# A change to a kernel

A Trainium2 kernel in raw Bass. Each change is traced through the code before it is run; then its result is given, and at the end why.

## The inputs

From the reference program:

~~~python
D_MODEL = 1024
BATCH = 1
SEQ = 256
DEPTH = 2
HEAD_DIM = 64
GDN_WIDTH = 3 * D_MODEL // 8
CONV_WIDTH = D_MODEL // 4
FOX_WIDTH = D_MODEL - GDN_WIDTH - CONV_WIDTH
MIX_WIDTH = GDN_WIDTH + CONV_WIDTH + FOX_WIDTH
GDN_HEADS = GDN_WIDTH // HEAD_DIM
FOX_HEADS = FOX_WIDTH // HEAD_DIM
GDN_SHORT_CONV = 4
GDN_CHUNK = 64
CONV_KERNEL = 31
FOX_BLOCK = 128
FFN_DENSE = ((8 * D_MODEL // 3 + 127) // 128) * 128
N_EXPERTS = 8
TOP_K = 2
FFN_EXPERT = 7 * D_MODEL // 2
MOE_BLOCK = 128
N_DENSE = (DEPTH + 1) // 2
N_MOE = DEPTH // 2
DEEPNORM_ALPHA = (2 * DEPTH) ** 0.25
DEEPNORM_BETA = (8 * DEPTH) ** -0.25
LN_EPS = 1e-5
NORM_EPS = 1e-6
IN_SIZES = (GDN_WIDTH, GDN_WIDTH, GDN_WIDTH, GDN_HEADS, GDN_HEADS, GDN_WIDTH,
            2 * CONV_WIDTH,
            FOX_WIDTH, FOX_WIDTH, FOX_WIDTH, FOX_HEADS)
IN_COLS = sum(IN_SIZES)
GRID_W = 64
CTX_LEN = 256
N_MIXERS = 4
Q_BLOCK = 128
ROPE_BASE = 10000.0
EPS = 1e-6
NEG_INF = -1e30
GQA_HEADS = 16
GQA_KV_HEADS = 4
def setup_inputs(seed=0):
    out = dict(first_inputs(seed))
    for name, value in second_inputs(seed + 1).items():
        if name != "x":
            out[name + "_2"] = value
    return out
def setup_inputs(seed=0):
    import zlib
    import numpy as np
    out = dict(_drawn_inputs(seed))
    spreads = {}
    factors = {'mix_scale': 3.266,
     'gdn_norm_w': 4.116,
     'cnv_dw_b': 5.077,
     'cnv_ln_g': 4.997,
     'cnv_ln_b': 8.0,
     'norm1_g_2': 8.0,
     'norm2_g_2': 6.481,
     'ffn_conv_b_2': 7.099,
     'gqa_q_norm_g_2': 8.0,
     'gqa_k_norm_g_2': 8.0,
     'mla_q_norm_g_2': 8.0,
     'mla_kv_norm_g_2': 8.0,
     'final_norm_g_2': 2.787}
    for name, (base, spread) in spreads.items():
        noise = np.random.default_rng([zlib.crc32(name.encode()), seed]).standard_normal(out[name].shape)
        drawn = base * np.exp(spread * noise) if base else spread * noise
        out[name] = jnp.asarray(drawn.astype(out[name].dtype))
    for name, factor in factors.items():
        out[name] = (out[name] * factor).astype(out[name].dtype)
    return out
~~~

## The kernel

This version passes the check below. Parts that the changes do not touch are left out, as marked.

~~~python
from contextlib import ExitStack
import numpy as np
import concourse.bass as bass
from concourse import mybir
P = 128
F32 = mybir.dt.float32
ALU = mybir.AluOpType
ACT = mybir.ActivationFunctionType
AX = mybir.AxisListType.X
D = 1024
T = 256
TT = T // P
KD = D // P
H1 = 6
HD = 64
# ... lines 16 to 18 left out
KF = F1 // P
# ... lines 20 to 26 left out
SLOT = 16
RING = 6
NBANK = 4
STAGES_A = [("in0", 25, 8), ("out0", 8, 8), ("up0", 2 * KF, 8), ("down0", 8, KF), ("in1", 25, 8), ("out1", 8, 8)]
# ... lines 31 to 37 left out
CK = 4
MOE_SLOTS = (2 * KE * KD + KD * KE) // SLOT
NDVE = 10
# ... lines 41 to 64 stand in the diff
    for n, ph in enumerate(ups):
# ... lines 66 to 84 left out
    at, out = 0, {}
# ... lines 86 to 104 left out
def build(nc, ws_a, ws_moe, ws_b, xT, ctxT, cT, pvec, prow, wsmall, wrouter, cst_d, out):
    with ExitStack() as ctx:
        sems = {}
        def sem(name):
            if name not in sems:
                sems[name] = ctx.enter_context(nc.semaphore(name))
            return sems[name]
        def sb(name, shape, dtype=F32):
            return ctx.enter_context(nc.sbuf_tensor(name, shape, dtype))
        ring = sb("ring", [P, RING * SLOT * P])
        X = sb("X_sb", [P, 2, KD, T])
        Y = sb("Y", [P, 2, KD, T])
        MIX = sb("MIX", [P, 2, KD, T])
        arena = sb("arena", [P, 22272])
        cst = sb("cst_sb", [P, NCST])
        pv = sb("pv", [P, NPV])
        pr = sb("pr", [P, 2, 24])
# ... lines 122 to 128 stand in the diff
        P1f = P1[:, :, :].rearrange("p b c -> p (b c)")
        def arena_at(at, n):
            return arena[:, at:at + n]
        def c_(name, n=P):
            return cst[:, CST[name]:CST[name] + n]
        def v_(name, j=0, n=1):
            return pv[:, PV[name] + j:PV[name] + j + n]
        Yf = Y[:, :, :, :].rearrange("p s k t -> p (s k t)")
        Xf = X[:, :, :, :].rearrange("p s k t -> p (s k t)")
        Mf = MIX[:, :, :, :].rearrange("p s k t -> p (s k t)")
        x1, y1, mix1 = X[:, 1], Y[:, 1], MIX[:, 1]
# ... lines 140 to 145 left out
        cacc = Xf[:, 600:600 + 2 * T].rearrange("p (m t) -> p m t", m=2)
        foxvf = Xf[:, 1200:1200 + 768].rearrange("p (m t) -> p m t", m=3)
        qkvs = arena_at(0, 2304).rearrange("p (m t) -> p m t", m=9)
        tok = arena_at(2304, 2304)
        csq = Yf[:, 3168:3680].rearrange("p (m t) -> p m t", m=2)
# ... lines 151 to 156 left out
        def bd(j):
            return arena_at(13056 + G * HD * j, G * HD)
# ... lines 159 to 170 left out
        P1v = P1[:, :, 0:384].rearrange("p (i h) c -> p i h c", h=2)
# ... lines 172 to 184 left out
        ss = small[:, 288:312]
# ... lines 186 to 190 left out
        stat = small[:, 512:544]
        gs = rt[:, 0:16].rearrange("p (k c) -> p k c", c=2)
        picks = rt[:, 128:144].rearrange("p (t e) -> p t e", t=TT)
        dest = rt[:, 144:148].rearrange("p (j t) -> p j t", j=2)
        gate = rt[:, 148:152].rearrange("p (j t) -> p j t", j=2)
# ... lines 196 to 199 left out
        over = route[:, 64:120].rearrange("p (e k) -> p e k", e=NE)
# ... lines 201 to 210 stand in the diff
        PB = arena_at(16896, 3072).rearrange("p (b c) -> p b c", b=6)
        PTB = arena_at(19968, 2048).rearrange("p (b c) -> p b c", b=4)
        HN = arena_at(0, 4096).rearrange("p (s k t) -> p s k t", s=2, k=KD)
# ... lines 214 to 252 left out
        ln_eps, rms_eps = stat[:, 20:21], stat[:, 21:22]
# ... lines 254 to 259 left out
            def take(self, name, n=1):
                self.taken[name] = self.taken.get(name, 0) + n
                self.eng.wait_ge(sem(name), self.taken[name])
            def link(self, ins, name=None):
                s = sem(name) if name else self.own
                self.made[s.name] = self.made.get(s.name, 0) + 1
                ins.then_inc(s, 1)
                self.eng.wait_ge(s, self.made[s.name])
        def tile_ready(eng, i):
            eng.wait_ge(sem("tile_done"), i + 1)
# ... lines 270 to 273 left out
        def wait_out(eng, i):
            eng.wait_ge(sem(f"evacuated{i % NBANK}"), i // NBANK + 1)
# ... lines 276 to 296 left out
        def bc(ap, shape):
            return ap.to_broadcast(shape)
        block = ctx.enter_context(nc.Block())
        @block.sync
# ... lines 301 to 310 stand in the diff
            sp.dma_start(pr[:, :, :], prow).then_inc(sem("rows_in"), 16)
# ... lines 312 to 319 stand in the diff
                part, i = PHASES[ph]
                if c == 1:
                    sp.wait_ge(sem("x_even"), 12)
                    sp.wait_ge(sem("x_odd"), 12)
# ... lines 324 to 326 left out
                for h in range(2):
                    if i < PK:
                        src = ws_up[up_index(ph), h, :, :, st * CK * P:(st + 1) * CK * P]
                    else:
# ... lines 331 to 349 stand in the diff
            sp.wait_ge(sem("stored"), 16 * TT)
        @block.tensor
        def _(pe):
            C = Count(pe, "pe_own")
            def weights(n):
                pe.wait_ge(sem(f"weights{n % RING}"), 16 * (n // RING + 1))
            def blockap(n, j):
                at = (n % RING) * SLOT * P + j * P
                return ring[:, at:at + P]
            def linear_part(name, m, k, rhs, n, at, upto, ready=None):
                i = TILE[name] + m
                if at == 0 and i >= NBANK:
                    pe.wait_ge(sem(f"evacuated{i % NBANK}"), i // NBANK)
                for kk in range(at, upto):
                    b = m * k + kk
                    s = SLOT0[name] + b // SLOT
                    if b % SLOT == 0:
                        weights(s)
                    if ready:
                        ready(kk)
                    ins = nc.tensor.matmul(bank(i, n), blockap(s, b % SLOT), rhs(kk),
                                           start=kk == 0, stop=kk == k - 1)
                if upto == k:
                    ins.then_inc(sem("tile_done"), 1)
# ... lines 374 to 380 left out
                    ins = nc.tensor.matmul(out_ap, c_("ones") if lhs is None else lhs, rhs(kk),
                                           start=kk == 0, stop=kk == k - 1)
# ... lines 383 to 386 left out
                ins = nc.tensor.matmul(P1[:, 0, 0:T], c_("ones"), y[:, k, :], start=k == 0, stop=k == KD - 1)
                if k == KD - 1:
                    ins.then_inc(sem("ln_mean"), 1)
# ... lines 390 to 393 left out
                    ins = nc.tensor.matmul(P1[:, 1, 0:T], c_("ones"), SQN[:, k * T:(k + 1) * T], start=k == 0, stop=k == KD - 1)
                ins.then_inc(sem("ln_var"), 1)
# ... lines 396 to 406 left out
                ins = nc.tensor.matmul(P1[:, 0, 0:n], c_("ones"), SQH[:, k, 0:n], start=k == 0, stop=k == KD - 1)
# ... lines 408 to 460 left out
            for l in range(2):
                for t in range(TT):
                    for k in range(KD):
                        if l and t == 0:
                            x_wait(k)
                        ins = nc.tensor.matmul(P1[:, 0, 32 * t:32 * t + 18], x1[:, k, t * P:(t + 1) * P], wsm[:, l, k, :],
                                               start=k == 0, stop=k == KD - 1)
# ... lines 468 to 475 stand in the diff
                        ins = nc.tensor.transpose(P1[:, 2 * i + j // 3, j % 3 * P:(j % 3 + 1) * P],
                                                  qkvs[:, m, j % 2 * P:(j % 2 + 1) * P], c_("ident"))
# ... lines 478 to 490 left out
                def chunks(lhs, rhs, i, h):
                    for r in range(6):
                        g = 2 * r + h
                        for c in (0, HD):
                            ins = nc.tensor.matmul(P1[c:c + HD, 2 * i + h, r * HD:(r + 1) * HD],
# ... lines 496 to 501 stand in the diff
                    nc.tensor.matmul(P1[:, 3, j * G:(j + 1) * G], c_(mname), gst, start=True, stop=True)
# ... lines 503 to 510 left out
                nc.tensor.matmul(P1[:, 3, 6:12], c_("ones"), lft[:, 0], start=False, stop=True)
                for j in range(3):
                    ins = nc.tensor.matmul(P1[:, j, :], c_("ones"), foxA[:, j * 512:(j + 1) * 512], start=True, stop=True)
# ... lines 514 to 542 left out
                tiles_in(17, 18)
# ... lines 544 to 565 stand in the diff
                    for i in range(2):
                        c = i * HD
                        ins = nc.tensor.matmul(P1[r:r + HD, i, g // 2 * HD:(g // 2 + 1) * HD], kbe[c:c + HD, g],
# ... lines 569 to 578 stand in the diff
                    for hp in range(3):
# ... lines 580 to 584 left out
                    for hp in range(3):
                        ins = nc.tensor.matmul(P1[c:c + HD, 1, hp * P:(hp + 1) * P], FM[:, 3, hp * 2 + t, c:c + HD],
# ... lines 587 to 593 stand in the diff
                            hp, tg, par = g // 4, (g // 2) % 2, g % 2
                            if tg == t:
# ... lines 596 to 626 stand in the diff
                          lambda h, j: foxV[:, j, h * HD:(h + 1) * HD], foxP, foxPT)
                linear_normed(f"out{l}", KD, lambda k: mix1[:, k, :])
                if l == 0:
                    linear("up0", 2 * KF, KD, lambda k: x1[:, k, :], T, ready=x_wait)
                    linear_normed("down0", KF, lambda k: HID[:, k * T:(k + 1) * T],
                                  ready=lambda k: wait_out(pe, TILE["up0"] + 2 * k + 1))
                else:
# ... lines 634 to 641 left out
                    nc.tensor.matmul(P1[:, 2, 0:P], c_("ones"), c_("tri"), start=True, stop=True).then_inc(sem("ramp"), 1)
# ... lines 643 to 650 left out
                    nc.tensor.matmul(P1[:, 1, 8:16], c_("ones"), picks[:, 0], start=False, stop=True)
                    nc.tensor.matmul(P1[:, 1, 16:24], c_("ones"), picks[:, 0], start=True, stop=False)
                    nc.tensor.matmul(P1[:, 1, 16:24], c_("ones"), picks[:, 1], start=False, stop=True)\
# ... lines 654 to 739 left out
# ... lines 740 to 771 stand in the diff
                if l == 0:
# ... lines 773 to 776 left out
                    def head_rot(m):
                        C.take("head_normed")
                        src = Q2[:, 1, m] if m < 8 else K2[:, 1, m - 8]
# ... lines 780 to 790 left out
                    wait_out(pe, TILE["gin"] + 13)
# ... lines 792 to 795 left out
                            ins = nc.tensor.transpose(P1f[:, i * P:(i + 1) * P], VF2[:, m, t * P:(t + 1) * P], c_("ident"))
                    ins.then_inc(sem("v_flipped"), 1)
# ... lines 798 to 861 left out
        def _(act):
# ... lines 863 to 867 left out
            def attention(pairs, src, pb, ptb):
                n = len(pairs)
                for p in range(n + 2):
                    if p < n:
                        w = pairs[p][2] * P
                        for u in (2 * p, 2 * p + 1):
                            A.take("row_max")
                            a.activation(pb[:, u % 6, 0:w], src(u, w), ACT.Exp, bias=stat[:, u % 4:u % 4 + 1],
                                         accum_out=stat[:, 4 + u % 4:5 + u % 4]).then_inc(sem("exps"), 1)
# ... lines 877 to 885 left out
            def root(ap):
# ... lines 887 to 893 stand in the diff
                    a.activation(SQN[:, 2 * j * T:2 * (j + 1) * T], y[:, 2 * j:2 * j + 2].rearrange("p k t -> p (k t)"),
                                 ACT.Square).then_inc(sem("ln_sq"), 1)
                warm(ACT.Sqrt)
                A.take("ln_var")
                a.activation(rstd[:, 0:T], P1[:, 1, 0:T], ACT.Sqrt, bias=ln_eps, scale=1.0 / D).then_inc(sem("ln_std"), 1)
                for k in range(0, KD, 2):
                    A.take("ln_scaled")
                    a.activation(x1[:, k], y[:, k], ACT.Identity, bias=v_(b, k), scale=neg_gain[g][:, k:k + 1])\
                        .then_inc(sem("x_even"), 1)
            def squares(name, segs):
# ... lines 904 to 909 stand in the diff
                A.take("rms_sum")
                n = segs * T
                a.activation(rstd[:, 0:n], P1[:, 0, 0:n], ACT.Sqrt, bias=rms_eps, scale=1.0 / D).then_inc(sem("rms_std"), 1)
# ... lines 913 to 919 stand in the diff
                def conv_in(m):
                    tile_ready(act, base + m)
                    tile_out(a.activation(cpre[:, m, 3:3 + T], bank(base + m, T), ACT.Copy), base + m)
                def side_in(m):
                    i = base + m
                    tile_ready(act, i)
                    if m < 11:
                        tile_out(a.activation(upad[:, m - 9, CONVK - 1:], bank(i, T), ACT.Copy), i)
                    elif m < 13:
                        tile_out(a.activation(cacc[:, m - 11, :], bank(i, T), ACT.Sigmoid), i)
                    elif m < 16:
                        tile_out(a.activation(gateS[:, (m - 13) * T:(m - 12) * T], bank(i, T), ACT.Silu), i)
                    else:
                        k, mm = (m - 16) // 3, (m - 16) % 3
                        dst = (foxq, foxk, foxvf)[k][:, mm, :]
                        tile_out(a.activation(dst, bank(i, T), ACT.Copy, scale=0.125 if k == 0 else 1.0), i)
                def qkv_silu(k):
                    A.take("conv_qkv")
                    a.activation(qkvs[:, 3 * k:3 * k + 3], qkvs[:, 3 * k:3 * k + 3], ACT.Silu).then_inc(sem("qkv_act"), 1)
# ... lines 939 to 949 left out
                a.activation(smn[:, :, 6:12], smz[:, :, 6:12], ACT.Exp, scale=-1.0).then_inc(sem("exp_gates"), 1)
                A.take("one_plus")
# ... lines 952 to 957 stand in the diff
# ... lines 958 to 965 left out
                a.activation(decT, decT, ACT.Exp).then_inc(sem("decay_exp"), 1)
# ... lines 967 to 980 left out
                a.activation(ss, ss, ACT.Sqrt, bias=rms_eps).then_inc(sem("ss_std"), 1)
# ... lines 982 to 990 left out
                side_in(16)
                read_fm(3, 1)
# ... lines 993 to 1031 stand in the diff
                    for m in range(KF):
                        i = TILE["up0"] + 2 * m
# ... lines 1034 to 1037 left out
                else:
                    A.take("top_diff")
                    a.activation(rt[:, 64:66], rt[:, 64:66], ACT.Exp).then_inc(sem("top_exp"), 1)
# ... lines 1041 to 1059 left out
                    for c in range(NCH):
# ... lines 1061 to 1065 left out
                        for kk in range(CK):
# ... lines 1067 to 1074 left out
                            for j, e in enumerate(mine):
                                act.reg_mov(at, act.to_reg(e))
                                e = act.snap(at, min_val=0, max_val=1024 * (NE - 1))
                                src = mring[c % 2][:, bass.ds(e, 1024)].rearrange("p (h k c) -> p h k c", h=2, k=CK)[:, :, kk]
# ... lines 1079 to 1082 left out
                    for j in range(3):
                        act.wait_ge(sem("hidden_flipped"), 2 * PK * NPART + j + 1)
                        a.activation(SELT[:, 2 * j:2 * j + 2].rearrange("p g t -> p (g t)"), P1[:, 2 + j % 2, :], ACT.Copy)\
# ... lines 1086 to 1102 stand in the diff
                        i = TILE["gin"] + m
                        tile_ready(act, i)
                        if m < 12:
# ... lines 1106 to 1109 left out
                            a.activation(SQ[:, m % 2, :], RAW[:, m % 2, :], ACT.Square).then_inc(sem("head_sq"), 1)
# ... lines 1111 to 1184 left out
        def _(dve):
# ... lines 1186 to 1208 left out
                    L(v.tensor_scalar(x1[:, k], y[:, k], neg_gain[g][:, k:k + 1], v_(b, k), ALU.mult, ALU.add), "x_odd")
# ... lines 1210 to 1234 left out
                                              ALU.mult), "probs")
# ... lines 1236 to 1241 stand in the diff
                                    cst[c:c + HD, CST[name]:CST[name] + n * P].rearrange("p (m c) -> p m c", c=P)[:, :, c:c + HD]))
# ... lines 1243 to 1245 left out
            for l in range(2):
# ... lines 1247 to 1296 left out
                    L(v.tensor_reduce(ss[:, 12 * k:12 * k + 12], g3(sqv), AX, ALU.add), "ss_sum" if k else None)
# ... lines 1298 to 1349 left out
                for h in range(2):
# ... lines 1351 to 1356 stand in the diff
                            V.take("inv_step")
# ... lines 1358 to 1360 left out
                    if lev < 4:
# ... lines 1362 to 1367 stand in the diff
                    L(v.tensor_scalar(gateS[:, m * T:(m + 1) * T], gateS[:, m * T:(m + 1) * T], v_(f"mix{l}", m), None,
# ... lines 1369 to 1372 left out
                V.take("u_ready", 2)
# ... lines 1374 to 1382 stand in the diff
                                      ALU.subtract), "v_new")
                    V.take("qs")
                    if n < 3:
# ... lines 1386 to 1390 left out
                        for par in range(2):
                            r = par * HD
# ... lines 1393 to 1401 stand in the diff
                    L(v.tensor_tensor(O1[:, h::2], O1[:, h::2], P1h(0, h), ALU.add))
                L(v.tensor_tensor(U, O1, O1, ALU.mult))
                L(v.tensor_reduce(ss[:, 0:12], U, AX, ALU.add), "ss_sum")
# ... lines 1405 to 1410 stand in the diff
                                             P1[:, h, 0:384], v_(f"gnorm{l}"), gateS[:, 384 * h:384 * h + 384],
# ... lines 1412 to 1425 left out
                for m in range(KD - NBANK, KD):
                    wait_out(dve, TILE[f"out{l}"] + m)
# ... lines 1428 to 1440 left out
                else:
# ... lines 1442 to 1477 left out
                    L(v.tensor_tensor_scan(pref, c_("ones", NE), nblk, 0.0, ALU.mult, ALU.add))
# ... lines 1479 to 1547 left out
                    for k in range(KD):
# ... lines 1549 to 1555 stand in the diff
            def inverse(n):
                V.take("rms_std")
                L(v.reciprocal(rstd[:, 0:n], rstd[:, 0:n]))
            def scaled(segs, shift):
                if segs == 2:
# ... lines 1561 to 1576 stand in the diff
                for m in range(KD):
                    i = TILE[name] + m
# ... lines 1579 to 1601 stand in the diff
                    L(v.tensor_scalar(gq8, v_("gqg"), HD ** -0.5, None, ALU.mult))
# ... lines 1603 to 1711 left out
    for dim, name, heads, at in ((64, "64", 2, 0), (32, "96", 1, 64)):
# ... lines 1713 to 1740 left out
    ws_a = np.concatenate([
        tiles(win[0], in_cols, KD), tiles(z["w_out"][0], full, KD), up_pair(z["ffn_w1"][0], z["ffn_w3"][0], KF),
        tiles(z["ffn_w2"][0], full, KF), tiles(win[1], in_cols, KD), tiles(z["w_out"][1], full, KD)])
# ... lines 1744 to 1753 left out
    uq = z["mla_w_uq_2"][0]
# ... lines 1755 to 1757 left out
    ada = [tiles(z["ada_w_2"][l], [m * P for m in range(48)], KD) for l in range(2)]
    ws_b = np.concatenate(
        [ada[0], tiles(gq, full + kdup + [1280, 1408], KD), tiles(z["gqa_w_out_2"][0], full, KD)] + ffn(0)
        + [ada[1], tiles(mi, [0, P, 2 * P, 384, 512, rope_cols], KD), tiles(uq, uq_cols, 3),
           tiles(z["mla_w_ukv_2"][0], [m * P for m in range(16)], 2), tiles(z["mla_w_out_2"][0], full, KD)] + ffn(1))
# ... lines 1763 to 1803 left out
~~~

## The check

Each version is built for the chip and then run in the instruction-level simulator with its race detector on. The run must end, and the outputs must be finite and agree with the reference within bounds. A version can fail by a data race, a semaphore race, a deadlock, NaN or inf, wrong values, a read of memory that it has not written, or a refusal by the build. The simulator fills memory that was never written with NaN and refuses most reads of bytes that still belong to an earlier tile.

## Change 1, to the kernel above

~~~diff
--- before.py
+++ after.py
@@ -41,24 +41,36 @@
 STAGES_B = [("ada0", 24, SLOT), ("gin", 14, 8), ("gout", 8, 8), ("fup0", 2 * KF, 8), ("fdown0", 8, KF),
             ("ada1", 24, SLOT), ("min", 6, 8), ("uq", 16, 3), ("ukv", 16, 2), ("mout", 8, 8),
             ("fup1", 2 * KF, 8), ("fdown1", 8, KF)]
+ORDER = ["in0", "ada0", "out0", "up0", "down0", "in1", "ada1", "out1", "moe",
+         "gin", "gout", "fup0", "fdown0", "min", "uq", "ukv", "mout", "fup1", "fdown1"]
 def plan():
-    tile, slot = {}, {}
-    t = s = 0
-    last = []
-    for group in (STAGES_A, None, STAGES_B):
-        if group is None:
-            slot["moe"] = s
+    size, source = {}, {}
+    for array, group in (("a", STAGES_A), ("b", STAGES_B)):
+        at = 0
+        for name, n, k in group:
+            size[name] = n, k
+            source[name] = array, at
+            at += -(-n * k // SLOT)
+        source[array] = at
+    tile, slot, src, free = {}, {}, [], []
+    t = done = 0
+    for name in ORDER:
+        slot[name] = len(src)
+        if name == "moe":
             continue
-        for name, n, k in group:
-            tile[name], slot[name] = t, s
-            slots = -(-n * k // SLOT)
-            last += [t + min(n * k - 1, SLOT * j + SLOT - 1) // k for j in range(slots)]
+        n, k = size[name]
+        array, at = source[name]
+        slots = -(-n * k // SLOT)
+        src += [(array, at + j) for j in range(slots)]
+        if name.startswith("ada"):
+            free += [("ada_done", done + j // 3 + 1) for j in range(slots)]
+            done += slots // 3
+        else:
+            tile[name] = t
+            free += [("tile_done", t + min(n * k - 1, SLOT * j + SLOT - 1) // k + 1) for j in range(slots)]
             t += n
-            s += slots
-    return tile, slot, last
-TILE, SLOT0, LAST_TILE = plan()
-N_A = SLOT0["moe"]
-N_B = len(LAST_TILE) - N_A
+    return tile, slot, src, free, source["a"], source["b"]
+TILE, SLOT0, SOURCE, FREE, N_A, N_B = plan()
 def moe_phases():
     ups = [(part, i) for part in range(NPART) for i in range(PK)]
     out = []
@@ -122,7 +134,7 @@
         wsm = sb("wsm", [P, 2, KD, 18])
         wrt = sb("wrt", [P, KD, NE])
         cvec = sb("cvec", [P, KD, 2])
-        mod = sb("mod", [P, 48, 2])
+        mod = sb("mod", [P, 2, 48, 2])
         small = sb("small", [P, 640])
         P0 = ctx.enter_context(nc.psum_tensor("P0", [P, NBANK, 512], F32))
         P1 = ctx.enter_context(nc.psum_tensor("P1", [P, NBANK, 512], F32))
@@ -201,10 +213,10 @@
         past = route[:, 120:240].rearrange("p (b e) -> p b e", b=NDYN)
         owner = route[:, 240:255]
         state = sb("state", [P, 3, P])
-        csil = state[:, 0:2, :].rearrange("p a (b c) -> p (a b) c", c=32)
-        ADR = arena_at(12288, 2048).rearrange("p (b c) -> p b c", b=NBANK)
+        csil = Mf[:, 1536:1792].rearrange("p (k c) -> p k c", c=32)
+        ADR = arena_at(3584, 1024).rearrange("p (b c) -> p b c", b=2)
         rstd = sb("rstd", [P, 512])
-        foxV = bd(8).rearrange("p (t c) -> p t c", t=TT)
+        foxV = arena_at(11520, 768).rearrange("p (t c) -> p t c", t=TT)
         SC = arena_at(0, 1024).rearrange("p (b c) -> p b c", b=4)
         foxP = arena_at(1024, 1536).rearrange("p (b c) -> p b c", b=6)
         foxPT = arena_at(2560, 1024).rearrange("p (b c) -> p b c", b=4)
@@ -301,10 +313,12 @@
         def _(sp):
             def slot_dma(pos, src):
                 return sp.dma_start(ring[:, pos * SLOT * P:(pos + 1) * SLOT * P], src)
-            def stream(n, src, i):
+            def stream(n):
                 if n >= RING:
-                    sp.wait_ge(sem("tile_done"), LAST_TILE[n - RING] + 1)
-                slot_dma(n % RING, src[i]).then_inc(sem(f"weights{n % RING}"), 16)
+                    name, count = FREE[n - RING]
+                    sp.wait_ge(sem(name), count)
+                array, i = SOURCE[n]
+                slot_dma(n % RING, (ws_a if array == "a" else ws_b)[i]).then_inc(sem(f"weights{n % RING}"), 16)
             sp.dma_start(X[:, 1], xT).then_inc(sem("x_in"), 16)
             sp.dma_start(cst[:, :], cst_d).then_inc(sem("consts_in"), 16)
             sp.dma_start(pv[:, :], pvec).then_inc(sem("params_in"), 16)
@@ -312,8 +326,8 @@
             sp.dma_start(wsm[:, :, :, :], wsmall).then_inc(sem("small_in"), 16)
             sp.dma_start(wrt[:, :, :], wrouter).then_inc(sem("router_in"), 16)
             sp.dma_start(cvec[:, :, :], cT).then_inc(sem("c_in"), 16)
-            for n in range(N_A):
-                stream(n, ws_a, n)
+            for n in range(SLOT0["moe"]):
+                stream(n)
             sp.wait_ge(sem("tile_done"), TILE["out1"] + 8)
             for c in range(NCH):
                 ph, st = CHUNKS[c]
@@ -331,19 +345,19 @@
                         t = (2 * (i - PK) + h) * KE + PK * part
                         src = ws_dn[2 * KE * KD // SLOT + t // SLOT, :, :, t % SLOT * P:(t % SLOT + CK) * P]
                     sp.dma_start(to[:, :, h], src).then_inc(sem(f"moe_w{c % 2}"), 16)
-            for i in range(N_B):
-                n = N_A + i
+            for n in range(SLOT0["moe"], len(SOURCE)):
+                i = n - SLOT0["moe"]
                 if i < RING:
                     if n % RING < 4:
                         chunk_over(sp, NCH - 2)
                     else:
                         unit_over(sp, (CK * NCH - 1) // 3 * 3)
-                    slot_dma(n % RING, ws_b[i]).then_inc(sem(f"weights{n % RING}"), 16)
+                    slot_dma(n % RING, ws_b[SOURCE[n][1]]).then_inc(sem(f"weights{n % RING}"), 16)
                     if i == RING - 1:
                         sp.wait_ge(sem("combined"), KD)
                         sp.dma_start(X[:, 0], ctxT).then_inc(sem("ctx_in"), 16)
                 else:
-                    stream(n, ws_b, i)
+                    stream(n)
             for t in range(TT):
                 sp.wait_ge(sem("out_ready"), t + 1)
                 sp.dma_start(out[t * P:(t + 1) * P, :], Yf[:, t * D:(t + 1) * D]).then_inc(sem("stored"), 16)
@@ -468,8 +482,6 @@
                 ins.then_inc(sem("gates_raw"), 1)
                 def tiles_in(a, b):
                     linear(f"in{l}", b - a, KD, lambda k: x1[:, k, :], T, first=a)
-                def part_in(m, at, upto):
-                    linear_part(f"in{l}", m, KD, lambda k: x1[:, k, :], T, at, upto)
                 def flip_tok(k, i):
                     for j in range(6):
                         m = 3 * k + j // 2
@@ -496,6 +508,25 @@
                                                    lhs[c:c + HD, g], cident[c:c + HD] if rhs is None else rhs[c:c + HD, g],
                                                    start=True, stop=True)
                     return ins
+                def ada(g, at, upto):
+                    s = SLOT0[f"ada{l}"] + 3 * g
+                    if at == 0:
+                        for j in range(3):
+                            weights(s + j)
+                    for k in range(at, upto):
+                        for j in range(3):
+                            pos = (s + j) % RING * SLOT * P
+                            w = ring[:, pos:pos + SLOT * P].rearrange("p (m k c) -> p m k c", m=2, k=KD)[:, :, k]
+                            ins = nc.tensor.matmul(P0[32 * j:32 * j + 32, g // 2, 256 * (g % 2):256 * (g % 2) + 256],
+                                                   csil[:, k, :], w, start=k == 0, stop=k == KD - 1)
+                    if upto == KD:
+                        ins.then_inc(sem("ada_done"), 1)
+                def ada_flip(b):
+                    C.take("ada_rows")
+                    for q in range(4):
+                        ins = nc.tensor.transpose(P0[:, b, 96 * q:96 * q + 96], ADR[0:96, b % 2, q * P:(q + 1) * P],
+                                                  c_("ident")[0:96, 0:96])
+                    ins.then_inc(sem("ada_flipped"), 1)
                 tiles_in(0, 3)
                 C.take("decay_in")
                 for j, mname in enumerate(("triT", "blk", "half0", "half1")):
@@ -544,22 +575,43 @@
                 C.take("fm_ready")
                 for h in range(2):
                     gram(0, 2, 1, h).then_inc(sem("gram"), 1)
-                tiles_in(18, 22)
+                tiles_in(18, 25)
+                for b in range(NBANK):
+                    wait_out(pe, TILE[f"in{l}"] + 24 - b)
+                C.take("gram_read", 2)
+                for j in range(6):
+                    ins = nc.tensor.transpose(P1[:, 2 + j // 3, j % 3 * P:(j % 3 + 1) * P],
+                                              foxvf[:, j % 3, j // 3 * P:(j // 3 + 1) * P], c_("ident"))
+                ins.then_inc(sem("v_flipped"), 1)
+                if l == 0:
+                    C.take("c_ready")
                 C.take("inv_y_read", 2)
-                C.take("gram_read", 2)
                 for lev in range(1, 6):
                     C.take("level_in")
                     for h in range(2):
                         if lev > 1:
                             C.take("inv_zt_read")
                         chunks(g3(MT[lev % 2]), g3(XI), 0, h).then_inc(sem("inv_y"), 1)
+                    ada(lev - 1, 0, 3)
+                    if lev == 1:
+                        C.take("v_ready")
                     for h in range(2):
                         C.take("inv_y_read")
                         if lev < 5:
                             chunks(g3(XT), g3(YB), 1, h).then_inc(sem("inv_step"), 1)
                         chunks(g3(YB), g3(XT), 0, h).then_inc(sem("inv_step"), 1)
+                    if lev == 5:
+                        C.take("conv_out")
+                        for m in range(2):
+                            ins = nc.tensor.matmul(P1[:, 3, 0:T], c_("ones"), cacc[:, m, :], start=m == 0, stop=m == 1)
+                        ins.then_inc(sem("ln_mean"), 1)
+                    ada(lev - 1, 3, KD)
+                    if lev in (3, 5):
+                        ada_flip(lev // 2 - 1)
                 for h in range(2):
                     C.take("inv_zt_read")
+                    if h:
+                        C.take("ln_sq")
                     chunks(g3(XT), vb, 1, h).then_inc(sem("u_new"), 1)
                 for g in range(G):
                     r = g % 2 * HD
@@ -569,10 +621,9 @@
                                                g3(XT)[c:c + HD, g], start=True, stop=True)
                 ins.then_inc(sem("w_new"), 1)
                 C.take("u_ready", 2)
-                C.take("conv_out")
                 for m in range(2):
-                    ins = nc.tensor.matmul(P1[:, 3, 0:T], c_("ones"), cacc[:, m, :], start=m == 0, stop=m == 1)
-                ins.then_inc(sem("ln_mean"), 1)
+                    ins = nc.tensor.matmul(P1[:, 3, 0:T], c_("ones"), csq[:, m, :], start=m == 0, stop=m == 1)
+                ins.then_inc(sem("ln_var"), 1)
                 C.take("w_ready", 2)
                 for n in range(4):
                     t, c = n // 2, (n % 2) * HD
@@ -587,7 +638,7 @@
                                                state[:, hp, :], start=True, stop=True)
                     ins.then_inc(sem("qs"), 1)
                     if n < 3:
-                        part_in(22 + n, 0, 3)
+                        ada(5 + n, 0, 3)
                     C.take("v_new")
                     if n < 3:
                         for g in range(G):
@@ -596,31 +647,22 @@
                                 ins = nc.tensor.matmul(P1[par * HD:(par + 1) * HD, 2, hp * HD:(hp + 1) * HD],
                                                        kg[c:c + HD, g], vn[c:c + HD, g], start=True, stop=True)
                         ins.then_inc(sem("state_add"), 1)
-                        part_in(22 + n, 3, KD)
-                        if n == 2:
-                            C.take("ln_sq")
-                            for m in range(2):
-                                ins = nc.tensor.matmul(P1[:, 3, T:2 * T], c_("ones"), csq[:, m, :], start=m == 0, stop=m == 1)
-                            ins.then_inc(sem("ln_var"), 1)
+                        ada(5 + n, 3, KD)
+                        if n == 1:
+                            ada_flip(2)
                         C.take("state_ready")
                 C.take("qs_read")
                 for h in range(2):
                     ins = chunks(g3(AT), vn, 0, h)
                 ins.then_inc(sem("intra"), 1)
-                C.take("ln_std", 3 if l else 1)
-                for b in range(NBANK):
-                    wait_out(pe, TILE[f"in{l}"] + 24 - b)
-                for j in range(6):
-                    ins = nc.tensor.transpose(P1[:, 2 + j // 3, j % 3 * P:(j % 3 + 1) * P],
-                                              foxvf[:, j % 3, j // 3 * P:(j // 3 + 1) * P], c_("ident"))
-                ins.then_inc(sem("v_flipped"), 1)
+                ada_flip(3)
                 C.take("delta_out")
                 for r in range(6):
                     ins = nc.tensor.transpose(P1[:, r // 3, r % 3 * P:(r % 3 + 1) * P],
                                               O1[:, 2 * r:2 * r + 2, :].rearrange("p g d -> p (g d)"), c_("ident"))
                 ins.then_inc(sem("delta_flipped"), 1)
                 C.take("delta_read")
-                C.take("v_ready")
+                C.take("mod_ready", 2 * NBANK)
                 attention(FOX_PAIRS,
                           lambda h, t, nk: (foxq[h % 2 * HD:h % 2 * HD + HD, h // 2, t * P:(t + 1) * P],
                                             foxk[h % 2 * HD:h % 2 * HD + HD, h // 2, 0:nk * P]),
@@ -740,32 +782,10 @@
                     variance()
             for k in range(KD):
                 x_wait(k)
-            C.take("c_ready")
             for k in range(KD):
                 square_of(k, 2 * T)
             for l in range(2):
-                for m in range(NBANK):
-                    wait_out(pe, TILE[f"ada{l}"] - NBANK + m)
-                for g in range(8):
-                    s = SLOT0[f"ada{l}"] + 3 * g
-                    for j in range(3):
-                        weights(s + j)
-                    for k in range(KD):
-                        for j in range(3):
-                            at = (s + j) % RING * SLOT * P
-                            w = ring[:, at:at + SLOT * P].rearrange("p (m k c) -> p m k c", m=2, k=KD)[:, :, k]
-                            ins = nc.tensor.matmul(P0[32 * j:32 * j + 32, g // 2, 256 * (g % 2):256 * (g % 2) + 256],
-                                                   csil[:, k, :], w, start=k == 0, stop=k == KD - 1)
-                            if k == KD - 1:
-                                ins.then_inc(sem("tile_done"), 1)
                 C.take("rms_std")
-                for b in range(NBANK):
-                    C.take("ada_rows")
-                    for q in range(4):
-                        ins = nc.tensor.transpose(P1[:, b, 96 * q:96 * q + 96], ADR[0:96, b, q * P:(q + 1) * P],
-                                                  c_("ident")[0:96, 0:96])
-                    ins.then_inc(sem("ada_flipped"), 1)
-                C.take("mod_ready", 2 * NBANK)
                 n = 2 * T
                 def both(buf):
                     return lambda k: buf[:, :, k, :]
@@ -887,7 +907,7 @@
                 A.take("inverse_var")
                 A.link(a.activation(ap, ap, ACT.Sqrt), "inverse_std")
             def warm(function):
-                a.activation(stat[:, 24:25], c_("ones", 1), function)
+                A.link(a.activation(stat[:, 24:25], c_("ones", 1), function))
             def layer_norm(y, g, b):
                 for j in range(KD // 2):
                     A.take("ln_xc")
@@ -904,6 +924,8 @@
                 for k in range(KD):
                     if name:
                         wait_out(act, TILE[name] + k)
+                    else:
+                        A.take("x_odd" if k % 2 else "x_even")
                     src, dst = (X[:, :, k], SQH[:, k].rearrange("p (s t) -> p s t", s=2)) if segs == 2 else (x1[:, k], SQH[:, k, 0:T])
                     a.activation(dst, src, ACT.Square).then_inc(sem("sq"), 1)
                 warm(ACT.Sqrt)
@@ -913,7 +935,7 @@
             def shifts(segs, shift):
                 for k in range(0, KD, 3 - segs):
                     A.take("norm_scaled")
-                    a.activation(HN[:, 1, k], HN[:, 1, k], ACT.Identity, bias=mod[:, shift + k, 0:1], scale=gs[:, k, 0:1])\
+                    a.activation(HN[:, 1, k], HN[:, 1, k], ACT.Identity, bias=mod[:, l, shift + k, 0:1], scale=gs[:, k, 0:1])\
                         .then_inc(sem("norm_act"), 1)
             for l in range(2):
                 base = TILE[f"in{l}"]
@@ -952,6 +974,10 @@
                 a.activation(sma, sme, ACT.Ln).then_inc(sem("softplus"), 1)
                 for m in range(3):
                     conv_in(m)
+                if l == 0:
+                    act.wait_ge(sem("c_in"), 16)
+                    A.take("c_room")
+                    a.activation(csil[:, :, 0:2], cvec[:, :, :], ACT.Silu).then_inc(sem("c_ready"), 1)
                 A.take("decay_tok")
                 A.link(a.activation(eg, gcs[:, 0:12], ACT.Exp))
                 A.link(a.activation(el, el, ACT.Exp), "chunk_exp")
@@ -993,39 +1019,48 @@
                 for h in range(2):
                     A.take("inv_y")
                     a.activation(half(XI, h), P1h(0, h), ACT.Copy).then_inc(sem("inv_y_read"), 1)
-                for m in range(17, 22):
+                for m in range(17, 25):
                     side_in(m)
+                A.take("v_flipped")
+                a.activation(foxV, P1v[:, 1], ACT.Copy).then_inc(sem("v_ready"), 1)
+                def ada_rows(b):
+                    act.wait_ge(sem("ada_done"), 8 * l + 2 * b + 2)
+                    if b >= 2:
+                        act.wait_ge(sem("ada_flipped"), NBANK * l + b - 1)
+                    a.activation(ADR[0:96, b % 2], P0[0:96, b, :], ACT.Copy).then_inc(sem("ada_rows"), 1)
                 for lev in range(1, 6):
                     for h in range(2):
                         A.take("inv_y")
                         a.activation(half(YB, h), P1h(0, h), ACT.Copy).then_inc(sem("inv_y_read"), 1)
+                    if lev in (2, 4):
+                        ada_rows(lev // 2 - 1)
+                A.take("ln_xc")
+                a.activation(csq, cacc, ACT.Square).then_inc(sem("ln_sq"), 1)
+                warm(ACT.Sqrt)
                 for h in range(2):
                     A.take("u_new")
                     a.activation(U[:, h::2], P1h(1, h), ACT.Copy).then_inc(sem("u_ready"), 1)
+                A.take("ln_var")
+                a.activation(rstd[:, 0:T], P1[:, 3, 0:T], ACT.Sqrt, bias=ln_eps, scale=0.5 / P).then_inc(sem("ln_std"), 1)
                 for n in range(4):
                     t, c = n // 2, (n % 2) * HD
                     A.take("qs")
                     dst = O1[c:c + HD].rearrange("p (h b) d -> p h (b d)", h=3)[:, :, t * P:(t + 1) * P]
                     A.link(a.activation(dst, P1[c:c + HD, 1, 0:384].rearrange("p (h d) -> p h d", h=3), ACT.Copy), "qs_read")
-                    if n == 1:
-                        A.take("ln_xc")
-                        a.activation(csq, cacc, ACT.Square).then_inc(sem("ln_sq"), 1)
-                    if n < 3:
-                        side_in(22 + n)
-                    else:
-                        A.take("ln_var")
-                        a.activation(rstd[:, 0:T], P1[:, 3, T:2 * T], ACT.Sqrt, bias=ln_eps, scale=0.5 / P)\
-                            .then_inc(sem("ln_std"), 1)
-                A.take("ss_sum")
-                a.activation(ss[:, 0:12], ss[:, 0:12], ACT.Sqrt, bias=rms_eps, scale=1.0 / HD).then_inc(sem("ss_std"), 1)
-                A.take("v_flipped")
-                a.activation(foxV, P1v[:, 1], ACT.Copy).then_inc(sem("v_ready"), 1)
+                    if n == 0:
+                        ada_rows(2)
+                    if n == 2:
+                        ada_rows(3)
                 A.take("ln_scaled")
                 for m in range(2):
                     A.link(a.activation(upad[:, m, 0:T], cacc[:, m], ACT.Silu, bias=v_(f"clb{l}", m), scale=v_(f"clg{l}", m)))
                 for m in range(2):
                     ins = a.activation(mix1[:, 3 + m], upad[:, m, 0:T], ACT.Copy, scale=v_(f"mix{l}", 3 + m))
                 A.link(ins, "conv_normed")
+                warm(ACT.Sqrt)
+                A.take("ss_sum")
+                a.activation(ss[:, 0:12], ss[:, 0:12], ACT.Sqrt, bias=rms_eps, scale=1.0 / HD).then_inc(sem("ss_std"), 1)
+                warm(ACT.Exp)
                 attention(FOX_PAIRS, lambda u, w: SC[:, u % 4, 0:w], foxP, foxPT)
                 layer_norm(y1, f"lmg{l}", f"lmb{l}")
                 if l == 0:
@@ -1086,17 +1121,11 @@
                             .then_inc(sem("hidden_stored"), 1)
                 yl = YN if l else y1
                 layer_norm(yl, f"lfg{l}", f"lfb{l}")
-            act.wait_ge(sem("c_in"), 16)
-            A.take("c_room")
-            A.link(a.activation(csil[:, :, 0:2], cvec[:, :, :], ACT.Silu), "c_ready")
             act.wait_ge(sem("ctx_in"), 16)
-            A.take("x_odd", 16)
+            A.take("x_odd", 12)
+            A.take("x_even", 12)
             squares(None, 2)
             for l in range(2):
-                for b in range(NBANK):
-                    tile_ready(act, TILE[f"ada{l}"] + 6 * b + 5)
-                    A.link(a.activation(ADR[0:96, b], P0[0:96, b, :], ACT.Copy), "ada_rows")
-                    act.sem_inc(sem(f"evacuated{b}"), 24 // NBANK)
                 shifts(2, 0)
                 if l == 0:
                     for m in range(14):
@@ -1236,6 +1265,7 @@
             dve.wait_ge(sem("consts_in"), 16)
             L(v.memset(state[:, :, :], 0.0))
             L(v.memset(ln_eps, LN_EPS))
+            L(v.memset(csil, 0.0), "c_room")
             for c in (0, HD):
                 for at, name, n in ((0, "ident", 1), (1, "triT", 2), (3, "m0T", 6)):
                     L(v.tensor_copy(CM[c:c + HD, at:at + n],
@@ -1351,6 +1381,14 @@
                     V.take("gram")
                     L(v.tensor_tensor(half(AT, h), P1h(1, h), half(decT, h), ALU.mult), "gram_read")
                 taps(11, 17)
+                def modulation(b):
+                    V.take("ada_flipped")
+                    for g in range(2):
+                        m = 12 * b + 6 * g
+                        L(v.tensor_tensor(mod[:, l, m:m + 6, :].rearrange("p (j h) c -> p h j c", h=2),
+                                          P0[:, b, 192 * g:192 * g + 192].rearrange("p (h j r) -> p h j r", h=2, j=3)[:, :, :, 0:2],
+                                          bc(v_(f"adab{l}", m, 6).rearrange("p (j h) -> p h j", h=2).unsqueeze(3), [P, 2, 3, 2]),
+                                          ALU.add), "mod_ready")
                 for lev in range(1, 6):
                     for h in range(2):
                         if lev < 5:
@@ -1362,6 +1400,10 @@
                         L(v.tensor_tensor(g3(MT[lev % 2]), g3(LT), mb(clevel(lev + 2)), ALU.mult), "level_in")
                     if lev < 5:
                         taps(14 + 3 * lev, 17 + 3 * lev if lev < 4 else CONVK)
+                modulation(0)
+                V.take("ln_mean")
+                L(v.tensor_scalar(rstd[:, 0:T], P1[:, 3, 0:T], 0.5 / P, None, ALU.mult))
+                L(v.tensor_tensor(cacc, cacc, bc(rstd[:, 0:T].unsqueeze(1), [P, 2, T]), ALU.subtract), "ln_xc")
                 for m in range(13, 16):
                     wait_out(dve, base + m)
                 for m in range(3):
@@ -1374,9 +1416,11 @@
                 for n in range(4):
                     t, c = n // 2, (n % 2) * HD
                     if n == 1:
-                        V.take("ln_mean")
-                        L(v.tensor_scalar(rstd[:, 0:T], P1[:, 3, 0:T], 0.5 / P, None, ALU.mult))
-                        L(v.tensor_tensor(cacc, cacc, bc(rstd[:, 0:T].unsqueeze(1), [P, 2, T]), ALU.subtract), "ln_xc")
+                        V.take("ln_std")
+                        L(v.reciprocal(rstd[:, 0:T], rstd[:, 0:T]))
+                        L(v.tensor_tensor(cacc, cacc, bc(rstd[:, 0:T].unsqueeze(1), [P, 2, T]), ALU.mult), "ln_scaled")
+                    if n in (1, 2):
+                        modulation(n)
                     V.take("ws")
                     pick = [z[c:c + HD].rearrange("p (h b) d -> p h (b d)", h=3)[:, :, t * P:(t + 1) * P] for z in (vn, U)]
                     L(v.tensor_tensor(pick[0], pick[1], P1[c:c + HD, 0, 0:384].rearrange("p (h d) -> p h d", h=3),
@@ -1393,9 +1437,6 @@
                             sd = state[r:r + HD, :, r:r + HD]
                             L(v.tensor_tensor(sd, sd, P1[r:r + HD, 2, 0:192].rearrange("p (h d) -> p h d", h=3), ALU.add),
                               "state_ready" if par else None)
-                V.take("ln_std")
-                L(v.reciprocal(rstd[:, 0:T], rstd[:, 0:T]))
-                L(v.tensor_tensor(cacc, cacc, bc(rstd[:, 0:T].unsqueeze(1), [P, 2, T]), ALU.mult), "ln_scaled")
                 V.take("intra")
                 V.take("qs_read", 4)
                 for h in range(2):
@@ -1405,6 +1446,7 @@
                 V.take("ss_std")
                 L(v.reciprocal(ss[:, 0:12], ss[:, 0:12]))
                 L(v.tensor_tensor(O1, O1, gb(ss[:, 0:12], HD), ALU.mult), "delta_out")
+                modulation(3)
                 V.take("delta_flipped")
                 for h in range(2):
                     L(v.scalar_tensor_tensor(mix1[:, 0:3].rearrange("p m t -> p (m t)")[:, 384 * h:384 * h + 384],
@@ -1549,7 +1591,6 @@
                         V.take("combine")
                         L(v.scalar_tensor_tensor(YN[:, k], x1[:, k], ALPHA, P1[:, 2 + k % 2, 0:T], ALU.mult, ALU.add), "combined")
                 wide_norm(YN if l else y1, f"lfg{l}", f"lfb{l}")
-            L(v.memset(csil, 0.0), "c_room")
             dve.wait_ge(sem("ctx_in"), 16)
             def both_rows(ap, k=KD):
                 return ap
@@ -1561,16 +1602,16 @@
                     for k in range(KD):
                         L(v.tensor_tensor(HN[:, :, k], X[:, :, k], rstd[:, :].rearrange("p (s t) -> p s t", s=2), ALU.mult),
                           "norm_scaled")
-                        L(v.tensor_scalar(HN[:, 0, k], HN[:, 0, k], gs[:, k, 1:2], mod[:, shift + k, 1:2], ALU.mult, ALU.add),
+                        L(v.tensor_scalar(HN[:, 0, k], HN[:, 0, k], gs[:, k, 1:2], mod[:, l, shift + k, 1:2], ALU.mult, ALU.add),
                           "norm_dve")
                 else:
                     for k in range(0, KD, 2):
                         L(v.tensor_tensor(HN[:, 1, k:k + 2], x1[:, k:k + 2], bc(rstd[:, 0:T].unsqueeze(1), [P, 2, T]), ALU.mult),
                           "norm_scaled")
-                        L(v.tensor_scalar(HN[:, 1, k + 1], HN[:, 1, k + 1], gs[:, k + 1, 0:1], mod[:, shift + k + 1, 0:1],
+                        L(v.tensor_scalar(HN[:, 1, k + 1], HN[:, 1, k + 1], gs[:, k + 1, 0:1], mod[:, l, shift + k + 1, 0:1],
                                           ALU.mult, ALU.add), "norm_dve")
             def gain(gname, scale):
-                L(v.tensor_scalar(gs, mod[:, scale:scale + KD, :], 1.0, None, ALU.add))
+                L(v.tensor_scalar(gs, mod[:, l, scale:scale + KD, :], 1.0, None, ALU.add))
                 L(v.tensor_tensor(gs, gs, bc(v_(gname, 0, KD).unsqueeze(2), [P, KD, 2]), ALU.mult))
             def residual(name, segs, gate):
                 n = len(segs) * T
@@ -1579,23 +1620,15 @@
                     tile_ready(dve, i)
                     for j, s in enumerate(segs):
                         ins = v.scalar_tensor_tensor(X[:, s, m], bank(i)[:, j * T:(j + 1) * T],
-                                                     mod[:, gate + m, 1 - s:2 - s], X[:, s, m], ALU.mult, ALU.add)
+                                                     mod[:, l, gate + m, 1 - s:2 - s], X[:, s, m], ALU.mult, ALU.add)
                         if j == len(segs) - 1:
                             tile_out(ins, i)
                             wait_out(dve, i)
                         else:
                             L(ins)
             for l in range(2):
+                gain(f"n1g{l}", 8)
                 inverse(2 * T)
-                for b in range(NBANK):
-                    V.take("ada_flipped")
-                    for g in range(2):
-                        m = 12 * b + 6 * g
-                        L(v.tensor_tensor(mod[:, m:m + 6, :].rearrange("p (j h) c -> p h j c", h=2),
-                                          P1[:, b, 192 * g:192 * g + 192].rearrange("p (h j r) -> p h j r", h=2, j=3)[:, :, :, 0:2],
-                                          bc(v_(f"adab{l}", m, 6).rearrange("p (j h) -> p h j", h=2).unsqueeze(3), [P, 2, 3, 2]),
-                                          ALU.add), "mod_ready")
-                gain(f"n1g{l}", 8)
                 scaled(2, 0)
                 if l == 0:
                     gq8 = stat[:, 16:17]
~~~

### Trace

1. The diff in order.
 - `plan`: one ORDER list; ada leaves the tile count and its slots are freed by `ada_done`.
 - `mod` becomes [P,2,48,2]. `csil` moves to Mf 1536:1792, `ADR` to arena 3584:4608 with two slots, `foxV` to arena 11520:12288.
 - SP: `stream(n)` uses SOURCE and FREE.
 - PE: `ada` and `ada_flip` in P0 run between inverse levels and chunk steps. The v flip moves before the levels, the conv mean to level 5, and the variance after U. The old ada block goes.
 - ACT: linked `warm`, `c_ready` early, `ada_rows`, csq/ln_std earlier, takes of `x_even`.
 - DVE: early `c_room`, `modulation(b)`, conv norm earlier, `gain` before `inverse`.

2. Do the ring slots agree? in0 has 25*8=200 blocks, hence 13 slots, 0..12; ada0 takes 13..36; out0 starts at 37. Slot 13 has FREE ("ada_done",1), slot 16 has 2, slot 36 has 8; ada1 continues at 9. `stream(19)` waits for FREE[13]. `ada(0)` waits for slots 13, 14, 15, and its increment sits on the last matmul (k=7, j=2). The Trainium skill's tensor page says matmuls complete in program order, so one increment covers all three slots. The 48 added slots are a multiple of RING, so MoE's ring phase is unchanged. After MoE, gin takes source offset 24 in ws_b, which matches the host's concatenation. Each weights semaphore still advances only after its slot is freed.

3. Tile numbers: gin now follows out1 directly. `evacuated{i % NBANK}` loses both the 24 ada tiles and the removed `act.sem_inc(...,6)`, so the counts agree.

4. Does `ada` enter P0 too early? `wait_out` is called for in-tiles 24, 23, 22 and 21, one per bank. ACT runs `side_in` for 17..24 in order and those evacuate the banks. Groups 0..4 run in levels 1..5 and groups 5..7 in n=0..2. Group 1 starts in bank 0 columns 256:512 after group 0 has all eight k, so its cleared bits hurt no open sum. Group 7 against 6 in bank 3 is alike. The three j outputs occupy separate quadrants.

5. Rows and flips, l=0. `ada_rows(0)` waits for ada_done 2 at ACT level 2; PE gives it at the end of level 2. `ada_flip(0)` at level 3 takes ada_rows 1, then overwrites bank 0. `ada_rows(1)` waits for 4 at level 4, and flip(1) is at level 5. `ada_rows(2)` waits for 6 after n=0, and for ada_flipped 1 before reusing ADR slot 0. `ada_rows(3)` waits for 8 at n=2 and ada_flipped 2. Flip(2) stands at n=1, flip(3) after intra. For l=1 the values are 10, 12, 14, 16 and 5, 6, consistent. Each bank passes PE, ACT, PE, DVE with a wait at each handover.

6. Can these waits close a cycle? At n=0 ACT waits for ada(5) to finish, which needs `v_new`; DVE makes that after `ws` alone. DVE's modulation(2) at n=2 needs flip(2), which PE issues at n=1 before `state_ready`; its rows came from ACT at n=0. modulation(3) follows `delta_out`, while flip(3) precedes PE's take of it. PE takes 8 `mod_ready`, and DVE makes 4*2=8 per layer, before attention. No cycle appears.

7. P1 banks 2 and 3 in the moved v flip: `C.take("gram_read", 2)` precedes the transposes; ACT copies foxV and makes `v_ready`; PE takes that at level 1 before `chunks(...,1,h)` writes banks 2 and 3. The foxvf rows come from side_in 22..24, covered by the evacuation waits.

8. Is bank 3 free for the mean at level 5? PE has taken level 4's `inv_zt_read`, which in the visible h order comes after DVE's bank-3 read. Level 5 makes no i=1 chunk. DVE reads the mean, makes `ln_xc`, ACT makes `ln_sq`, and PE takes `ln_sq` before h=1 rewrites bank 3. The variance follows `u_ready` 2, after ACT's copies. State additions use bank 2 only. rstd passes from DVE to ACT through ln_xc, ln_sq and ln_var.

9. Is `conv_out` made before DVE waits for `ln_mean`? The taps end at level 4 with CONVK, before the new wait; the line that makes `conv_out` is left out. Printed lines show no later tap, so nothing printed establishes a deadlock.

10. `csil`: DVE zeroes all 256 columns with `c_room`, ACT writes columns 0:2 of each k and makes `c_ready`, PE takes it before the first ada. Layer 1 reuses the values. Which other names lie in Mf 1536:1792 is left out. mix1 starts at 2048, so its writes miss it.

11. `ADR` 3584:4608 overlaps tok 2304:4608; tok's last reads are left out, although the flips to tokens precede the levels. foxPT ends at 3584 and foxP at 2560, so attention does not touch ADR. foxV ends at 12288, before bd(0) at 13056. csq, 512 wide at Yf 3168, is now written before U; its neighbours' names are left out.

12. `squares(None, 2)`: ACT takes 12 x_even and 12 x_odd, then four of each, ending at 16. Four norms make 4 of each, total 16. PE's dropped ln_std take had its own ledger, and the remaining ln_sq count per layer is unchanged.

13. `gain` before `rms_std`: may ACT still read gs at l=1? DVE's fdown0 residual waited for tiles whose inputs required ACT's shifts, so those reads are finished. mod for l was written by DVE itself through L. The `mod[:, l, ...]` closures read the current l. `warm` now links on ACT's own semaphore and waits only for itself.

14. Space grows by 384 bytes for mod; NCST and NPV are left out, so a total cannot be formed. The flip gives [128,96] fp32 with a 96x96 identity, 384 columns within one bank, legal as before in P1.

15. The printed lines show every handover guarded. The riskiest new access is the conv mean in P1 bank 3 amid the inverse, closed by `inv_zt_read` before it and `C.take("ln_sq")` after it. The remaining doubt is aliasing of csil, ADR, foxV and csq in unprinted views. The forecast is a pass.

Verdict before the run: it passes the check (chance of passing: 75 in 100).

### Result

The version passed the check. It also gave the right result on a Trainium2 chip.

## Why change 1 passed

A near version failed with a data race:

~~~text
RaceCondition: Single-core race (core 0)
READ(X_sb) without proper synchronization with prior op WRITE(X_sb) which is Activation instruction #2102, but this READ is only synchronized with Activation instructions through #2101.
Prior Instruction I-34155 : ACT Activation wait:S[ln_scaled]>=15 out=[dt.float32@X_sb_set+2048:[[4096, 128], [1, 256]]] in=[dt.float32@MIX_set:[[4096, 128], [1, 256]], dt.float32@pv_set+282:[[785, 128], [1, 1]], dt.float32@small_set+568:[[640, 128], [1, 1]], 0] func=ActivationFunctionType.Identity  update:S[x_even]++1
[cut]
~~~

From that version to this one:

~~~diff
--- before.py
+++ after.py
@@ -925,6 +925,6 @@
                     if name:
                         wait_out(act, TILE[name] + k)
-                    elif k % 2:
-                        A.take("x_odd")
+                    else:
+                        A.take("x_odd" if k % 2 else "x_even")
                     src, dst = (X[:, :, k], SQH[:, k].rearrange("p (s t) -> p s t", s=2)) if segs == 2 else (x1[:, k], SQH[:, k, 0:T])
                     a.activation(dst, src, ACT.Square).then_inc(sem("sq"), 1)
@@ -1124,4 +1124,5 @@
             act.wait_ge(sem("ctx_in"), 16)
             A.take("x_odd", 12)
+            A.take("x_even", 12)
             squares(None, 2)
             for l in range(2):
~~~

The easy place to break is `squares(None, 2)`. ACT itself writes the even rows of `x1` in `layer_norm`, then reads `X[:, :, k]` with a Square. The old code had `A.link(a.activation(csil[:, :, 0:2], ...), "c_ready")` between the two. That wait on a later ACT instruction covered the writes. The change moves this line to layer 0, so another wait is needed.

It is `A.take("x_odd" if k % 2 else "x_even")` with `A.take("x_even", 12)` ahead. Each of four norms makes 4 `x_even`, 16 in all. After 12, k=0 waits for 13, the first even write of the last norm, and k=6 waits for 16.

The near version took only `x_odd`. Its message names the ACT write I-34155, #2102, at offset 2048 of `X_sb`, which is `x1` row 0. Its `ln_scaled` value of 15 fits the last norm: 9 in layer 0, then 1 for the conv and 4 for the first norm, so this is the next. The reader, likely the k=0 Square, was ordered only through #2101.

The rule, from the message and the repair together: a read on the same engine needs a wait that covers the write, such as one on the write or on a later compute instruction of that engine, or an explicit drain. Queue order does not supply it. The two hunks add exactly that wait.

The trace in hindsight. The forecast was right. Step 12 touches the deciding place: its counts recount correctly, 12 and then four of each, ending at 16. It treats them only as a ledger, though, and never says that ACT reads back its own even rows, or that the moved `c_ready` link used to order them. Step 15 calls the conv mean "the riskiest new access"; the run that failed points at the `X` read instead.

Steps 8, 9, 10 and 11 rested on left-out lines: the `inv_zt_read` maker, the `conv_out` maker, and the aliases of `csil`, `ADR`, `foxV` and `csq`. The pass settles these for the simulator, and the right chip result agrees. Step 14's open space total is settled by the build.

To carry over. When a change moves or removes a linked instruction on an engine, list the earlier writes of that same engine that its wait covered, and check that each later read of them there is still covered by a wait with the right count or by an explicit drain.
